# A change to a kernel

A Trainium2 kernel in raw Bass. Each change is traced through the code before it is run; then its result is given, and at the end why.

## The inputs

From the reference program:

~~~python
D_MODEL = 1024
BATCH = 1
SEQ = 512
DEPTH = 1
DEC_BATCH = 8
DEC_SEQ = 16
PAST_LEN = 1024
CHUNK = 64
CONV_W = 4
LRU_WIDTH = 1024
LRU_HEADS = 8
LRU_BLOCK = LRU_WIDTH // LRU_HEADS
LRU_C = 8.0
D_INNER = 2 * D_MODEL
SSD_HEAD_DIM = 64
SSD_HEADS = D_INNER // SSD_HEAD_DIM
SSD_GROUPS = 4
HEADS_PER_GROUP = SSD_HEADS // SSD_GROUPS
D_STATE = 128
SSD_CONV_DIM = D_INNER + 2 * SSD_GROUPS * D_STATE
N_BRANCH = 2
FFN_DIM = 2816
EPS = 1e-6
IN_COLS = 2 * LRU_WIDTH + D_INNER + SSD_CONV_DIM + SSD_HEADS + N_BRANCH * D_MODEL
kernel_name = 'hybrid_rglru_ssd_macaron_stream_step'
~~~

The reference program's inputs, by name, type and shape:

~~~text
x_prompt: float32 [1, 512, 1024]
x_sample: float32 [8, 16, 1024]
state_lru_conv: float32 [1, 8, 3, 1024]
state_lru_h: float32 [1, 8, 1024]
state_ssd_conv: float32 [1, 8, 3, 3072]
state_ssd_h: float32 [1, 8, 32, 64, 128]
norm_ffn1_g: float32 [1, 1024]
ffn1_w_up: float32 [1, 1024, 5632]
ffn1_w_down: float32 [1, 2816, 1024]
norm_mix_g: float32 [1, 1024]
w_in: float32 [1, 1024, 9248]
b_gate: float32 [1, 2048]
lru_conv_w: float32 [1, 4, 1024]
lru_conv_b: float32 [1, 1024]
lru_w_rg: float32 [1, 8, 128, 128]
lru_b_rg: float32 [1, 1024]
lru_w_ig: float32 [1, 8, 128, 128]
lru_b_ig: float32 [1, 1024]
lru_lambda: float32 [1, 1024]
ssd_conv_w: float32 [1, 4, 3072]
ssd_conv_b: float32 [1, 3072]
ssd_dt_bias: float32 [1, 32]
ssd_A_log: float32 [1, 32]
ssd_D: float32 [1, 32]
ssd_norm_g: float32 [1, 2048]
w_br_lru: float32 [1, 1024, 1024]
w_br_ssd: float32 [1, 2048, 1024]
w_out: float32 [1, 1024, 1024]
norm_ffn2_g: float32 [1, 1024]
ffn2_w_up: float32 [1, 1024, 5632]
ffn2_w_down: float32 [1, 2816, 1024]
norm_final_g: float32 [1024]
~~~

## The kernel

This version passes the check below. Parts that the changes do not touch are left out, as marked.

~~~python
from contextlib import ExitStack
import concourse.bass as bass
from concourse import mybir
F32 = mybir.dt.float32
F32R = mybir.dt.float32r
ACT = mybir.ActivationFunctionType
ALU = mybir.AluOpType
P = 128
D_MODEL = 1024
SEQ, DEC_B, DEC_L = 512, 8, 16
TOK = SEQ + DEC_B * DEC_L
HALF = TOK // 2
KT = D_MODEL // P
NT = TOK // P
FFN = 2816
FFN_GROUPS = [8, 8, 6]
HEADS, HD, NS = 32, 64, 128
GROUPS, HPG = 4, 8
PAIRS = HPG // 2
D_INNER = 2048
CONV_TILES = KT + 24
COL_GATE, COL_Z, COL_XBC, COL_DT, COL_MIX = 1024, 2048, 4096, 7168, 7200
# ... lines 23 to 27 left out
TINY = 1e-30
GELU_C, GELU_A = 0.7978845608028654, 0.044715
UP_UNITS = [2 * n for n in FFN_GROUPS]
# ... lines 31 to 45 stand in the diff
U_FFN2, O_FFN2 = U_OUT + KT, O_OUT + KT
U_END, O_FIN = U_FFN2 + FFN_UNITS, O_FFN2 + FFN_UNITS
V_SCW, V_SCB, V_LCB = 0, 96, 120
# ... lines 49 to 51 left out
SQ_FFN1, SQ_MIX, SQ_GRP, SQ_FFN2 = 0, KT, 2 * KT, 2 * KT + GROUPS * SQG
XN_FFN1, XN_MIX, XN_GRP, XN_FFN2 = 0, KT, 2 * KT, 2 * KT + GROUPS * PAIRS
LV_P, LV_Q, LV_LA, LV_IX, LV_V, LV_U0, LV_AH, LV_U1, LV_A0, LV_SCAN, LV_Y = range(1, 12)
# ... lines 55 to 73 stand in the diff
    return buf[:, bass.ds(i, 1), :].rearrange("p o n -> p (o n)")
def halves(ap):
    return ap.rearrange("p (h c) -> p h c", h=2)
def sampled(ap):
    return ap.rearrange("p (b c) -> p b c", b=DEC_B)
def layer(nc, x_prompt, x_sample, state_lru_conv, state_lru_h, state_ssd_conv, state_ssd_h,
# ... lines 80 to 85 left out
    ctx = ExitStack()
    with ctx:
        def sb(stack, name, shape, dt=F32):
            return stack.enter_context(nc.sbuf_tensor(name, shape, dt))
        s = {n: ctx.enter_context(nc.semaphore(n)) for n in SEMAPHORES}
        resid = sb(ctx, "resid", [P, KT, TOK])
        act_hi = sb(ctx, "act_hi", [P, KT, TOK], F32R)
        act_lo = sb(ctx, "act_lo", [P, KT, TOK], F32R)
# ... lines 94 to 96 left out
        ident = sb(ctx, "ident", [P, P])
        ones = sb(ctx, "ones", [P, P])
        le_mask = sb(ctx, "le_mask", [P, 2, P])
# ... lines 100 to 106 stand in the diff
        tail = sb(ctx, "tail", [P, CONV_TILES, TAIL])
        h0_lru = sb(ctx, "h0_lru", [P, KT, DEC_B])
        h_tail = sb(ctx, "h_tail", [P, KT, 1 + DEC_B])
# ... lines 110 to 133 left out
        mix = ExitStack()
# ... lines 135 to 149 left out
        with ExitStack() as sc:
            dt_x, dt_e, dt_w, dt_l, dt_row, da_row, keep, e_row = (
                sb(sc, n, [HEADS, TOK]) for n in
                ("dt_x", "dt_e", "dt_w", "dt_l", "dt_row", "da_row", "keep", "e_row"))
            with ExitStack() as lru:
                w_gates = sb(lru, "w_gates", [P, 2, P])
                xc, t_r, t_i, l_a, l_t2, l_a2, l_u, g_2, g_q, g_t, h_seq = (
# ... lines 157 to 165 stand in the diff
            lmat = sb(sc, "lmat", [P, HPG, P])
            cbm = sb(sc, "cbm", [P, P])
            b_tok = sb(sc, "b_tok", [P, P])
# ... lines 169 to 177 stand in the diff
            with ExitStack() as dc:
                m_hi = sb(dc, "m_hi", [P, HPG, P], F32R)
                m_lo = sb(dc, "m_lo", [P, HPG, P], F32R)
# ... lines 181 to 186 left out
        pu = [ctx.enter_context(nc.psum_tensor(f"pu{i}", [P, 2, 512], F32)) for i in range(2)]
        pn = [ctx.enter_context(nc.psum_tensor(f"pn{i}", [P, 2, 512], F32)) for i in range(2)]
        x_spill = nc.dram_tensor("x_spill", [P, KT * TOK], F32, kind="Internal").ap()
        e_spill = nc.dram_tensor("e_spill", [HEADS, TOK], F32, kind="Internal").ap()
# ... lines 191 to 194 left out
        def out(o):
            return pu[o % 2][:, :, 0:HALF]
        FFNS = ((U_FFN1, O_FFN1, 0, ffn1_w_up[0], ffn1_w_down[0]),
                (U_FFN2, O_FFN2, 22, ffn2_w_up[0], ffn2_w_down[0]))
        W_IN = w_in[0]
# ... lines 200 to 208 left out
        def _(sp):
            def load(k, base, per, i, src, nk=KT, wide=False):
                side = (base + k) % 2
                if not (isinstance(i, int) and base + per * i + k < 2):
                    sp.wait_ge(s["w_lo_done"], per * i + (base + k - 1))
                dst = w_raw[:, side, 0:nk, :]
                if wide:
                    dst = w_raw[:, side, :, :].rearrange("p (k two) c -> p k (two c)", two=2)
                sp.dma_start(dst, src).then_inc(s[f"w_in{side}"], 16)
            def cols(w, c, k0=0, nk=KT, width=P):
                return w[k0 * P:(k0 + nk) * P, bass.ds(c, width)].rearrange("(k p) c -> p k c", p=P)
            def load_ffn(u, o, ci, w_up, w_down, first):
                tile0 = 0
                for gi, n, uu, _, _, ud, _ in ffn_plan(u, o, ci):
# ... lines 223 to 230 left out
                    with sp.Fori(0, KT // 2) as i:
                        for k in range(2):
                            load(k, ud, 2, i, cols(w_down, i * (2 * P) + k * P, tile0, n), n)
                    tile0 += n
            for t in range(NT):
# ... lines 236 to 246 stand in the diff
                for k in range(2):
                    load(4 + k, U_GRP, GRP_UNITS, g, cols(W_IN, g * P + (COL_XBC + D_INNER + k * 512)))
# ... lines 249 to 256 left out
            sp.wait_ge(s["gate_out"], GROUPS * 64)
# ... lines 258 to 268 left out
            for t in range(NT):
# ... lines 270 to 272 left out
                if t < NT - 1:
                    sp.wait_ge(s["y_dma"], 16 * (t + 1))
            sp.wait_ge(s["y_dma"], 16 * NT)
        @block.gpsimd
        def _(pool):
            steps = [0]
            def chain(ins):
                steps[0] += 1
                ins.then_inc(s["const"], 1)
                pool.wait_ge(s["const"], steps[0])
            chain(pool.memset(ident[:, :], 0.0))
            chain(pool.affine_select(out=ident[:, :], in_=ident[:, :], compare_op=ALU.not_equal, fill=1.0,
                                     base=0, pattern=[[-1, P]], channel_multiplier=1))
            chain(pool.memset(ones[:, :], 1.0))
# ... lines 287 to 293 stand in the diff
                chain(pool.affine_select(out=gt_mask[:, m, :], in_=gt_mask[:, m, :], compare_op=ALU.is_ge,
                                         fill=0.0, base=-1, pattern=[[-1, P]], channel_multiplier=1))
            for mask, inner in ((sampled(le_mask[:, 1, :]), [[0, DEC_L]]), (sampled(gt_mask[:, 1, :]), [[0, DEC_L]]),
                                (seq_mask[:, :], [])):
                chain(pool.affine_select(out=mask, in_=mask, compare_op=ALU.is_ge, fill=0.0, base=0,
# ... lines 299 to 309 stand in the diff
            pool.memset(acc_ssd[:, 1:KT, :], 0.0).then_inc(s["acc_zero"], 1)
            def history(n, c):
                pool.wait_ge(s["conv"], n * 7 + 1)
                dst = ext[:, EXT_P:EXT].rearrange("p (b c) -> p b c", b=DEC_B)[:, :, 0:HIST]
                src = tail[:, bass.ds(c, 1), HIST:TAIL].rearrange("p o (b w) -> p (o b) w", b=DEC_B)
                pool.tensor_copy(dst, src).then_inc(s["hist_in"], 1)
            def last_rows(n, c):
                pool.wait_ge(s["ext_in"], n * 3 + 3)
                dst = tail[:, bass.ds(c, 1), :].rearrange("p o w -> p (o w)")
                pool.tensor_copy(dst[:, 0:HIST], ext[:, SEQ:EXT_P]).then_inc(s["tail_in"], 1)
                src = ext[:, EXT_P:EXT].rearrange("p (b c) -> p b c", b=DEC_B)[:, :, DEC_L:DEC_L + HIST]
                pool.tensor_copy(dst[:, HIST:TAIL].rearrange("p (b w) -> p b w", b=DEC_B), src).then_inc(s["tail_in"], 1)
                pool.wait_ge(s["tail_in"], n * 2 + 2)
            def lru_front(j):
                pool.wait_ge(s["gates_mm"], j + 1)
                pool.dma_start(w_gates[:, 0, :], lru_w_rg[0, bass.ds(j, 1)].rearrange("o i j -> i (o j)")).then_inc(s["wg_in"], 16)
                pool.dma_start(w_gates[:, 1, :], lru_w_ig[0, bass.ds(j, 1)].rearrange("o i j -> i (o j)")).then_inc(s["wg_in"], 16)
                history(j, j)
                last_rows(j, j)
            def lru_tails(j):
                pool.wait_ge(s["lru_v"], j * LV + LV_SCAN)
                dst = h_tail[:, bass.ds(j, 1), :].rearrange("p o b -> p (o b)")
# ... lines 332 to 350 stand in the diff
                        pool.dma_start(h0[qq][:, a, :, :], h_src[bass.ds(g * PAIRS + (2 * qq + a), 1)].rearrange(
                            "o r b n -> r (o b) n")).then_inc(s[f"h0_in{qq}"], 16)
# ... lines 353 to 356 left out
                    history(n, c)
                    last_rows(n, c)
# ... lines 359 to 364 stand in the diff
                        if part is da_hr:
                            col = col.bitcast(F32)
                        pool.tensor_tensor(dst[:, :, :], col.unsqueeze(2).to_broadcast([P, HPG, P]), le,
                                           ALU.mult).then_inc(s["m_built"], 1)
# ... lines 369 to 376 stand in the diff
                pool.wait_ge(s["gate_out"], g * 64 + 48)
            pool.wait_ge(s["out_free"], O_TAIL)
# ... lines 379 to 386 left out
            pool.dma_start(g_fin[:, :], norm_final_g.rearrange("(o d) -> o d", o=1).to_broadcast([P, D_MODEL])).then_inc(s["gfin"], 16)
# ... lines 388 to 390 left out
        def _(pe):
# ... lines 392 to 405 left out
            def unit(ub, ob, per_u, per_o, i, hi, lo, nk=KT, ready=None):
                pe.wait_ge(s["w_lo_done"], i * per_u + (ub + 1))
                open_out(i * per_o + ob)
                products(out(ob), ub % 2, [(t, t) for t in range(nk)], hi, lo, ready)
# ... lines 410 to 415 left out
            def ffn(u, o, ci, sq0, xn0):
                norm_sum(sq0 + KT)
                cut = ("xh_done", "xl_done", xn0, 0)
                for gi, n, uu, ou, cc, ud, od in ffn_plan(u, o, ci):
                    with pe.Fori(0, n) as i:
                        for k in range(2):
                            unit(uu + k, ou + k, 2, 2, i, act_hi, act_lo,
                                 ready=cut if gi == 0 and k == 0 else None)
# ... lines 424 to 451 left out
            def lru_gates(j):
                pe.wait_ge(s["wg_in"], j * 32 + 32)
                pe.wait_ge(s["conv"], j * 7 + 8)
                for w in range(2):
                    for h in range(2):
# ... lines 457 to 476 stand in the diff
                          start=True, stop=True)
            pe.matmul(pn[1][:, 1, 0:(NT - 1) * HEADS], ones[:, :],
# ... lines 479 to 486 stand in the diff
                def sv(t, step):
                    pe.wait_ge(s["ssd_v"], g * SV_GRP + (SV * t + step))
                def scores(t):
                    tile = slice(t * P, (t + 1) * P)
                    if t == 0:
                        pe.wait_ge(s["xb_out"], g * 6 + 6)
                    else:
                        sv(t - 1, SV_T2)
                    for q in range(PAIRS):
                        ins = pe.transpose(pn[0][:, 0, q * P:(q + 1) * P], xf[:, q, tile], ident[:, :])
                    ins.then_inc(s["ssd_p"], 1)
                    pe.transpose(pn[0][:, 1, 0:P], xf[:, PAIRS, tile], ident[:, :])
# ... lines 499 to 509 stand in the diff
                            ins = pe.matmul(pn[1][:, b, :], gt_r[:, t // (NT - 1), :],
                                            m[:, 4 * b:4 * b + 4, :].rearrange("p h l -> p (h l)"),
                                            start=(part == 0), stop=(part == 1))
                    ins.then_inc(s["ssd_p"], 1)
                def inner(t):
                    sv(t, SV_G)
                    for h in range(HPG):
                        r = HD * (h % 2)
# ... lines 518 to 539 stand in the diff
                    if t < NT - 2:
                        grp_unit(UG_Z + t + 1)
# ... lines 542 to 544 left out
                    if t == 0:
                        pe.wait_ge(s["ht_zero"], g + 1)
# ... lines 547 to 550 left out
                    ins.then_inc(s["ssd_p"], 1)
# ... lines 552 to 566 left out
                def from_states(qq):
                    for a in range(2):
                        q = 2 * qq + a
                        pe.wait_ge(s["out_free"], g * GRP_OUTS + (O_GRP + OG_OLD[qq] + a + 1))
# ... lines 571 to 575 left out
                def new_states(qq):
                    for a in range(2):
                        o = O_GRP + OG_NEW[qq] + a
# ... lines 579 to 586 stand in the diff
                old_states(0)
                gate_unit(1)
# ... lines 589 to 591 left out
                pe.wait_ge(s["bseq"], g + 1)
                new_states(0)
                from_states(1).then_inc(s["ssd_p"], 1)
# ... lines 595 to 598 left out
                for r in range(4):
                    pe.wait_ge(s["w_lo_done"], g * GRP_UNITS + (U_GRP + UG_BR + r + 1))
                    for m in range(2):
                        o = O_GRP + OG_BR + 2 * r + m
                        open_out(g * GRP_OUTS + o)
                        products(out(o), (U_GRP + UG_BR + r) % 2, [(k, 2 * k + m) for k in range(PAIRS)], yn_hi, yn_lo,
                                 ready=("xh_done", "xl_done", g * PAIRS + XN_GRP, 0)
                                 if r == 0 and m == 0 else None)
            with pe.Fori(0, KT // 2) as i:
                for m in range(2):
                    unit(U_MRG + m, O_MRG + m, 2, 2, i, yl_hi, yl_lo,
                         ready=("yl_hi_done", "yl_lo_done", 0, 0) if m == 0 else None)
# ... lines 611 to 621 left out
            with pe.Fori(0, KT // 2) as i:
                for k in range(2):
                    unit(U_OUT + k, O_OUT + k, 2, 2, i, act_hi, act_lo,
                         ready=("mh_done", "ml_done", 0, 0) if k == 0 else None)
# ... lines 626 to 634 left out
        def _(act):
# ... lines 636 to 639 left out
            def take(u, o, per_u, per_o, i):
                act.wait_ge(s["out_ready"], i * per_o + (o + 1))
                cut_weights(u + 2, per_u, i)
# ... lines 643 to 658 left out
            def ffn(u, o, ci, n_norm, xn0, final):
# ... lines 660 to 663 left out
                for gi, n, uu, ou, cc, ud, od in ffn_plan(u, o, ci):
# ... lines 665 to 670 left out
                    last = final and gi == len(FFN_GROUPS) - 1
# ... lines 672 to 677 left out
            rows = [(ssd_conv_w[0].rearrange("w (k p) -> (w k) p", p=P), 0, 0),
# ... lines 679 to 684 left out
            for src, t, r in rows:
                act.dma_start(vec_rows[r:r + src.shape[0], t, :], src).then_inc(s["params"], 16)
            act.dma_start(hist_rows[:, 0:D_MODEL], state_lru_conv[0].rearrange("b w c -> (b w) c")).then_inc(s["params"], 16)
            act.dma_start(hist_rows[:, D_MODEL:], state_ssd_conv[0].rearrange("b w c -> (b w) c")).then_inc(s["params"], 16)
            act.dma_start(h0_rows[:, :], state_lru_h[0]).then_inc(s["params"], 16)
# ... lines 690 to 696 stand in the diff
            def lru_decay():
                lam = vec[:, V_LAM:V_LAM + KT]
# ... lines 699 to 710 left out
            def to_ext(o, per_o, i, n):
                act.wait_ge(s["hist_in"], n + 2)
                act.activation(ext[:, HIST:HIST + HALF], pu[o % 2][:, 0, 0:HALF], ACT.Copy).then_inc(s["ext_in"], 1)
                act.activation(ext[:, HIST + HALF:EXT_P], pu[o % 2][:, 1, 0:SEQ - HALF], ACT.Copy).then_inc(s["ext_in"], 1)
                act.activation(ext[:, EXT_P:EXT].rearrange("p (b c) -> p b c", b=DEC_B)[:, :, HIST:],
                               sampled(pu[o % 2][:, 1, SEQ - HALF:HALF]), ACT.Copy).then_inc(s["ext_in"], 1)
            def lru_front(j):
                take(U_LRU, O_LRU, 2, 2, j)
                to_ext(O_LRU, 2, j, j)
            def lru_head(j, last=False):
                def lv(step):
# ... lines 722 to 730 stand in the diff
                lv(LV_P)
                act.activation(halves(t_i[:, :]), pn[1][:, :, 0:HALF], ACT.Tanh, scale=0.5,
                               bias=v(j + V_BI)).then_inc(s["lru_a"], 1)
                lv(LV_Q)
                act.activation(g_t[:, :], g_q[:, :], ACT.Tanh, scale=GELU_C).then_inc(s["lru_a"], 1)
                lv(LV_LA)
                act.activation(l_a[:, :], t_r[:, :], ACT.Exp).then_inc(s["lru_a"], 1)
                act.activation(l_t2[:, :], t_r[:, :], ACT.Tanh).then_inc(s["lru_a"], 1)
                la(LA_A)
                act.activation(l_a2[:, :], l_a[:, :], ACT.Square).then_inc(s["lru_a"], 1)
                if not last:
# ... lines 742 to 750 stand in the diff
            act.wait_ge(s["dt_a"], 1)
            act.activation(dt_e[:, :], dt_e[:, :], ACT.Exp, scale=-1.0).then_inc(s["dt_a"], 1)
            act.activation(head_vec[:, 2:3], head_vec[:, 1:2], ACT.Exp).then_inc(s["dt_a"], 1)
            act.wait_ge(s["dt_v"], 4)
# ... lines 755 to 765 stand in the diff
                    k = UG_Z + q
                    take(U_GRP + k, O_GRP + k, GRP_UNITS, GRP_OUTS, g)
                    act.wait_ge(s["out_free"], g * GRP_OUTS + (O_GRP + k))
                    act.activation(halves(rtmp[:, :]), out(O_GRP + k), ACT.Tanh, scale=0.5).then_inc(s["z_th"], 1)
# ... lines 770 to 790 left out
                for t in range(NT):
                    act.wait_ge(s["ssd_p"], g * SP_GRP + (SP * t + SP_CB))
                    act.activation(b_tok[:, :], pn[0][:, 1, 0:P], ACT.Copy).then_inc(s["ssd_a"], 1)
                    act.wait_ge(s["ssd_p"], g * SP_GRP + (SP * t + SP_SEG))
                    act.activation(lmat[:, :, :].rearrange("p (b h) l -> p b (h l)", b=2), pn[1][:, :, :],
                                   ACT.Exp).then_inc(s["ssd_a"], 1)
# ... lines 797 to 800 left out
                    else:
                        for k in range(PAIRS):
                            act.wait_ge(s["yz"], g * SQG + (k + 1))
# ... lines 804 to 811 stand in the diff
                        act.dma_start(hp_dst[:, bass.ds(g * PAIRS, PAIRS), :], hp_rows[:, :, :]).then_inc(s["hp_out"], 16)
                for qq in range(2):
                    for a in range(2):
                        act.wait_ge(s["out_free"], g * GRP_OUTS + (O_GRP + OG_NEW[qq] + a + 1))
# ... lines 816 to 853 left out
        def _(dve):
            def stt(dst, a, scalar, b, op0, op1):
                return dve.scalar_tensor_tensor(out=dst, in0=a, scalar=scalar, in1=b, op0=op0, op1=op1)
# ... lines 857 to 861 left out
            def take(u, o, per_u, per_o, i, ahead=True):
                if ahead:
                    cut_weights(u + 2, per_u, i)
                dve.wait_ge(s["out_ready"], i * per_o + (o + 1))
# ... lines 866 to 894 left out
            def ffn(u, o, ci, n_norm, xn0, gain, final):
# ... lines 896 to 898 left out
                for gi, n, uu, ou, cc, ud, od in ffn_plan(u, o, ci):
# ... lines 900 to 905 left out
                        dve.tensor_tensor(halves(ff_h[:, :]), halves(ff_a[:, :]), out(ou + 1), ALU.mult).then_inc(s["out_free"], 1)
# ... lines 907 to 909 left out
                    last = final and gi == len(FFN_GROUPS) - 1
# ... lines 911 to 946 left out
            dve.tensor_copy(gt_r[:, :, :], gt_mask[:, :, :]).then_inc(s["gtr"], 1)
# ... lines 948 to 959 left out
            dve.tensor_copy(h0_lru[:, :, :].rearrange("p k b -> p (k b)"), pu[1][:, 1, 0:KT * DEC_B]).then_inc(s["out_free"], 1)
# ... lines 961 to 963 left out
            def convolve(dst, n, per_o, i, o, w, step, bias):
                dve.wait_ge(s["ext_in"], n * 3 + 3)
                es_ = ext[:, EXT_P:EXT].rearrange("p (b c) -> p b c", b=DEC_B)
                dp, ds = dst[:, 0:SEQ], sampled(dst[:, SEQ:TOK])
                dve.tensor_scalar(dp, ext[:, 0:SEQ], v(w), v(bias), ALU.mult, ALU.add).then_inc(s["out_free"], 1)
                dve.tensor_scalar(ds, es_[:, :, 0:DEC_L], v(w), v(bias), ALU.mult, ALU.add).then_inc(s["conv"], 1)
                for k in range(1, 4):
                    if k == 1:
                        dve.wait_ge(s["out_free"], i * per_o + (o + 1))
                    else:
                        dve.wait_ge(s["conv"], n * 7 + (2 * k - 1))
                    stt(dp, ext[:, k:k + SEQ], v(w + step * k), dp, ALU.mult, ALU.add).then_inc(s["conv"], 1)
                    dve.wait_ge(s["conv"], n * 7 + 2 * k)
                    stt(ds, es_[:, :, k:k + DEC_L], v(w + step * k), ds, ALU.mult, ALU.add).then_inc(s["conv"], 1)
            def lru_front(j):
                take(U_LRU, O_LRU, 2, 2, j)
                convolve(xc, j, 2, j, O_LRU, j + V_LCW, KT, j + V_LCB)
            def lru_head(j, last=False):
                def lv(step):
                    dve.wait_ge(s["lru_v"], j * LV + step)
                def la(step):
# ... lines 985 to 991 stand in the diff
                lv(LV_P)
                done(dve.tensor_tensor(halves(g_q[:, :]), halves(g_q[:, :]), out(O_LRU + r), ALU.mult))
                la(LA_TI)
                done(dve.tensor_scalar(t_r[:, :], t_r[:, :], 1.0, lru_c[:, bass.ds(j, 1)], ALU.add, ALU.mult))
                done(stt(t_i[:, :], t_i[:, :], 1.0, xc[:, :], ALU.add, ALU.mult))
                la(LA_TG)
                stt(halves(g_t[:, :]), halves(g_t[:, :]), 1.0, out(O_LRU + r), ALU.add, ALU.mult).then_inc(s["out_free"], 1)
                la(LA_A2)
                done(stt(l_t2[:, :], l_a2[:, :], 1.0, l_t2[:, :], ALU.add, ALU.mult))
                if not last:
                    lv(LV_IX)
                    lru_front(j + 1)
                la(LA_SQ)
                done(stt(l_u[:, :], t_i[:, :], 0.5, l_u[:, :], ALU.mult, ALU.mult))
                a0, u0 = l_a[:, SEQ:TOK:DEC_L], l_u[:, SEQ:TOK:DEC_L]
                done(dve.tensor_tensor(l_ah[:, :], a0, h0_lru[:, bass.ds(j, 1), :].rearrange("p o b -> p (o b)"), ALU.mult))
                lv(LV_AH)
                done(dve.tensor_tensor(u0, u0, l_ah[:, :], ALU.add))
                done(dve.memset(a0, 0.0))
                lv(LV_A0)
                dve.wait_ge(s["htail_in"], j * 2 + 1)
                done(dve.tensor_tensor_scan(h_seq[:, :], l_a[:, :], l_u[:, :], 0.0, ALU.mult, ALU.add))
# ... lines 1014 to 1022 stand in the diff
            chained("dt_v", 0, dve.memset(keep[:, 0:SEQ:P], 0.0), 2)
            chained("dt_v", 0, dve.memset(keep[:, SEQ:TOK:DEC_L], 0.0), 3)
            dve.wait_ge(s["dt_a"], 3)
            chained("dt_v", 0, dve.tensor_scalar(dt_w[:, :], dt_e[:, :], 1.0, None, ALU.add), 4)
            chained("dt_v", 0, dve.tensor_scalar(dt_row[:, :], dt_w[:, :], -1.0, TINY, ALU.add, ALU.add), 5)
            chained("dt_v", 0, dve.reciprocal(dt_row[:, :], dt_row[:, :]), 6)
            dve.wait_ge(s["dt_a"], 4)
            chained("dt_v", 0, stt(dt_l[:, :], dt_l[:, :], TINY, dt_e[:, :], ALU.add, ALU.mult), 7)
            chained("dt_v", 0, dve.tensor_tensor(dt_l[:, :], dt_l[:, :], dt_row[:, :], ALU.mult), 8)
            chained("dt_v", 0, stt(dt_row[:, :], dt_x[:, :], 0.0, dt_l[:, :], ALU.max, ALU.add), 9)
# ... lines 1033 to 1041 stand in the diff
            lru_head(KT - 1, True)
            with dve.Fori(0, GROUPS) as g:
                def done(ins):
                    ins.then_inc(s["ssd_v"], 1)
                def sp_(t, step):
                    dve.wait_ge(s["ssd_p"], g * SP_GRP + (SP * t + step))
                def sa(t, step):
# ... lines 1049 to 1054 stand in the diff
                    k = UG_Z + q
                    take(U_GRP + k, O_GRP + k, GRP_UNITS, GRP_OUTS, g)
                    dve.wait_ge(s["z_th"], g * PAIRS + (q + 1))
                    stt(halves(sz[:, q, :]), halves(rtmp[:, :]), 1.0, out(O_GRP + k), ALU.add, ALU.mult).then_inc(s["out_free"], 1)
                def gate(f):
                    take(U_GRP + UG_MIX + f, O_GRP + OG_MIX[f], GRP_UNITS, GRP_OUTS, g)
                    dve.wait_ge(s["gate_th"], g * 4 + (f + 1))
                    dve.tensor_scalar(gate_buf[f], gate_buf[f], 1.0, None, ALU.add).then_inc(s["out_free"], 1)
                for k in range(PAIRS + 2):
                    take(U_GRP + k, O_GRP + k, GRP_UNITS, GRP_OUTS, g)
                    c = g * PAIRS + k if k < PAIRS else g + (16 + 4 * (k - PAIRS))
# ... lines 1066 to 1073 stand in the diff
                    sp_(t, SP_CB)
                    sa(t, SA_BT)
                    done(dve.tensor_tensor(cbm[:, :], pn[0][:, 1, P:2 * P], le_mask[:, t // (NT - 1), :], ALU.mult))
# ... lines 1077 to 1086 left out
                    else:
                        def old_states(qq):
                            for a in range(2):
                                o = O_GRP + OG_OLD[qq] + a
                                dve.wait_ge(s["out_ready"], g * GRP_OUTS + (o + 1))
                                dve.tensor_copy(h0_t[:, a, :, :].rearrange("p (c b) n -> p c (b n)", c=2),
                                                pu[o % 2][:, :, :]).then_inc(s["out_free"], 1)
# ... lines 1094 to 1100 stand in the diff
                            for a in range(2):
                                o = O_GRP + OG_NEW[qq] + a
                                dve.wait_ge(s["out_ready"], g * GRP_OUTS + (o + 1))
                                dve.wait_ge(s["hs_step"], g * 4 + (2 * qq + a + 1))
# ... lines 1105 to 1110 stand in the diff
                            dve.tensor_tensor(xf[:, q, 0:SEQ], xf[:, q, 0:SEQ], sz[:, q, 0:SEQ], ALU.mult).then_inc(s["yz"], 1)
                        clear_sum(g + 2)
# ... lines 1113 to 1115 left out
                        old_states(1)
                        new_states(0)
# ... lines 1118 to 1126 stand in the diff
                    if t < NT - 1:
                        done(dve.tensor_tensor(ht[:, :, :], ht[:, :, :], per_head(e_tot[:, t, bass.ds(g * HPG, HPG)]), ALU.mult))
                        sv(t, SV_H0)
                        sp_(t, SP_ST)
# ... lines 1131 to 1138 stand in the diff
                        dve.tensor_copy(hp_rows[:, :, :].rearrange("p q n -> p (q n)"), pn[1][:, 1, :]).then_inc(s["hp_cp"], 1)
                sv(NT - 1, SV_Y_LAST)
                ys = xf[:, 0:PAIRS, SEQ:TOK]
                dve.tensor_tensor(ys, ys, sz[:, :, SEQ:TOK], ALU.mult).then_inc(s["yz"], 1)
                dve.wait_ge(s["sq_done"], g * SQG + (SQ_GRP + SQG))
                sampled_sum = rvar[:, SEQ:TOK]
                for q in range(PAIRS):
                    ins = dve.tensor_tensor(sampled_sum, sampled_sum, squares[:, 0, q * P:(q + 1) * P], ALU.add)
# ... lines 1147 to 1162 left out
                        dve.tensor_tensor(acc, acc, out(o), ALU.add).then_inc(s["out_free"], 1)
# ... lines 1164 to 1175 left out
                    dve.tensor_tensor(halves(m_a[:, :]), halves(gates[:, m, 0:TOK]), out(O_MRG + m), ALU.mult).then_inc(s["out_free"], 1)
# ... lines 1177 to 1186 left out
                dve.tensor_copy(dst.rearrange("p (b c) -> p b c", b=2), pu[o % 2][0:rows_, :, :]).then_inc(s["out_free"], 1)
# ... lines 1188 to 1194 left out
                        halves(feature_tile(x_res, i * 2 + k)), ALU.mult, ALU.add).then_inc(s["out_free"], 1)
# ... lines 1196 to 1236 left out
~~~

## The check

Each version is built for the chip and then run in the instruction-level simulator with its race detector on. The run must end, and the outputs must be finite and agree with the reference within bounds. A version can fail by a data race, a semaphore race, a deadlock, NaN or inf, wrong values, a read of memory that it has not written, or a refusal by the build. The simulator fills memory that was never written with NaN and refuses most reads of bytes that still belong to an earlier tile.

## Change 1, to the kernel above

~~~diff
--- before.py
+++ after.py
@@ -31,15 +31,15 @@
 FFN_UNITS = sum(UP_UNITS) + 8 * len(FFN_GROUPS)
 PRE_OUTS = 2 + 2 * NT
 U_FFN1, O_FFN1 = 0, PRE_OUTS
-U_LRU, O_LRU = U_FFN1 + FFN_UNITS, O_FFN1 + FFN_UNITS
-U_DT, O_DT = U_LRU + 2 * KT - 1, O_LRU + 2 * KT - 1
+U_DT, O_DT = U_FFN1 + FFN_UNITS, O_FFN1 + FFN_UNITS
+U_LRU, O_LRU = U_DT + 1, O_DT + 1
 GRP_UNITS, GRP_OUTS = 18, 30
 UG_Z, UG_MIX, UG_BR = 6, 10, 14
 OG_Z = 6
 OG_MIX = (10, 13, 20, 21)
 OG_OLD, OG_NEW = (11, 14), (16, 18)
 OG_BR = 22
-U_GRP, O_GRP = U_DT + 2, O_DT + 2
+U_GRP, O_GRP = U_LRU + 2 * KT, O_LRU + 2 * KT
 U_MRG, O_MRG = U_GRP + GROUPS * GRP_UNITS, O_GRP + GROUPS * GRP_OUTS
 O_TAIL, TAIL_OUTS = O_MRG + KT, 5
 U_OUT, O_OUT = U_MRG + KT, O_TAIL + TAIL_OUTS
@@ -55,19 +55,20 @@
 LV = 11
 LA_G2, LA_TR, LA_TI, LA_TG, LA_A, LA_T2, LA_A2, LA_SQ = range(1, 9)
 LA = 8
-SA_BT, SA_L, SA_ES = 1, 2, 3
-SA = 3
+SA_BT, SA_L = 1, 2
+SA = 2
 SV_CBM, SV_XD, SV_XDD, SV_G, SV_T1, SV_T2, SV_H0, SV_H1, SV_Y = range(1, 10)
 SV, SV_Y_LAST = 9, 7
 SV_GRP = 4 * SV + SV_Y_LAST
-SP_XT, SP_CB, SP_SEG, SP_YD, SP_E, SP_YO, SP_ST = range(1, 8)
-SP, SP_GRP = 7, 4 * 7 + 6
+SP_XT, SP_CB, SP_SEG, SP_YD, SP_YO, SP_ST = range(1, 7)
+SP, SP_GRP = 6, 4 * 6 + 5
+ES_PER = ((NT + 1) // 2 * 32, NT // 2 * 32)
 DT_V, DT_A = 16, 8
-N_PARAMS, N_CONST = 17, 18
+N_PARAMS, N_CONST = 19, 17
 SEMAPHORES = """const xin0 xin1 xin2 xin3 xin4 params w_in0 w_in1 w_hi_done w_lo_done out_ready out_free
 sq_clear sq_done sq_part sq_added sq_summed ln_ready rs_act rs_step xn_done xh_done xl_done ff_th ff_hi ff_lo start_v start_a
-hist_in ext_in conv tail_in wg_in gates_mm lru_v lru_a htail_in spill e_out eg_in
-dt_v dt_a dt_p gtr xb_th xb_out z_th eq_mm eq_cp m_built ht_zero ssd_p ssd_a ssd_v bseq
+hist_in ext_in conv tail_in wg_in gates_mm lru_v lru_a htail_in spill e_out es_in0 es_in1
+dt_v dt_a dt_p gtr xb_th xb_out z_th m_built ht_zero ssd_p ssd_a ssd_v bseq
 h0_in0 h0_in1 hs_step hs_out hp_mm hp_cp hp_out yz acc_zero gate_th gate_out gate_in0 gate_in1 mg_b mg_v yl_hi_done yl_lo_done
 mh_done ml_done reload tails_out gfin fin_a fin_v y_dma""".split()
 def feature_tile(buf, i):
@@ -100,7 +101,8 @@
         gt_mask = sb(ctx, "gt_mask", [P, 2, P])
         gt_r = sb(ctx, "gt_r", [P, 2, P], F32R)
         seq_mask = sb(ctx, "seq_mask", [P, DEC_B])
-        sel = sb(ctx, "sel", [HPG, PAIRS, P])
+        half_mask = sb(ctx, "half_mask", [P, DEC_B // 2])
+        d_skip = sb(ctx, "d_skip", [P, GROUPS * PAIRS])
         vec = sb(ctx, "vec", [P, 240])
         lam_t = sb(ctx, "lam_t", [P, 8, KT])
         lru_c = sb(ctx, "lru_c", [P, KT])
@@ -157,9 +159,6 @@
                     sb(lru, n, [P, TOK]) for n in
                     ("xc", "t_r", "t_i", "l_a", "l_t2", "l_a2", "l_u", "g_2", "g_q", "g_t", "h_seq"))
                 l_ah = sb(lru, "l_ah", [P, DEC_B])
-        e_g = sb(mix, "e_g", [HPG, TOK])
-        d_g = sb(mix, "d_g", [HPG, 1])
-        eq = sb(mix, "eq", [P, PAIRS * (DEC_B + 1)])
         xf = sb(mix, "xf", [P, PAIRS + 2, TOK])
         sz = sb(mix, "sz", [P, PAIRS, TOK])
         with ExitStack() as sc:
@@ -169,9 +168,9 @@
             xd = sb(sc, "xd", [P, HPG, HD])
             xdd = sb(sc, "xdd", [P, HPG, HD])
             ht = sb(sc, "ht", [P, HPG, HD])
-            b_seq = sb(sc, "b_seq", [P, DEC_B, NS])
+            b_seq = sb(sc, "b_seq", [P, DEC_B // 2, NS])
             h0_t = sb(sc, "h0_t", [P, 2, DEC_B, NS])
-            es = sb(sc, "es", [P, PAIRS * P])
+            es = sb(sc, "es", [P, 2, PAIRS, P])
             y_t = sb(sc, "y_t", [P, PAIRS, P])
             hp_rows = sb(sc, "hp_rows", [P, PAIRS, NS])
             h0_a = sb(sc, "h0_a", [P, 2, DEC_B, NS])
@@ -236,11 +235,10 @@
                 src = x_prompt[0, t * P:(t + 1) * P, :] if t < NT - 1 else x_sample.rearrange("b l d -> (b l) d")
                 sp.dma_start(x_rows[:, t, :], src).then_inc(s[f"xin{t}"], 16)
             load_ffn(*FFNS[0], True)
-            with sp.Fori(0, KT - 1) as j:
+            load(0, U_DT, 1, 0, cols(W_IN, COL_DT))
+            with sp.Fori(0, KT) as j:
                 for k in range(2):
                     load(k, U_LRU, 2, j, cols(W_IN, j * P + k * COL_GATE))
-            for k, c in enumerate(((KT - 1) * P, COL_DT, (KT - 1) * P + COL_GATE)):
-                load(k, U_LRU, 2, KT - 1, cols(W_IN, c))
             with sp.Fori(0, GROUPS) as g:
                 for k in range(PAIRS):
                     load(k, U_GRP, GRP_UNITS, g, cols(W_IN, g * 512 + (COL_XBC + k * P)))
@@ -287,7 +285,6 @@
             chain(pool.memset(le_mask[:, :, :], 1.0))
             chain(pool.memset(gt_mask[:, :, :], 1.0))
             chain(pool.memset(seq_mask[:, :], 1.0))
-            chain(pool.memset(sel[:, :, :], 0.0))
             for m in range(2):
                 chain(pool.affine_select(out=le_mask[:, m, :], in_=le_mask[:, m, :], compare_op=ALU.is_ge,
                                          fill=0.0, base=0, pattern=[[1, P]], channel_multiplier=-1))
@@ -299,11 +296,9 @@
                                          pattern=[[-DEC_L, DEC_B]] + inner, channel_multiplier=1))
                 chain(pool.affine_select(out=mask, in_=mask, compare_op=ALU.is_ge, fill=0.0, base=DEC_L - 1,
                                          pattern=[[DEC_L, DEC_B]] + inner, channel_multiplier=-1))
-            v4 = sel[:, :, :].rearrange("h q (two p) -> h q two p", two=2)
-            chain(pool.affine_select(out=v4, in_=v4, compare_op=ALU.not_equal, fill=1.0, base=0,
-                                     pattern=[[-2, PAIRS], [-1, 2], [0, HD]], channel_multiplier=1))
+            chain(pool.tensor_tensor(half_mask[:, :], seq_mask[:, 0:DEC_B // 2], seq_mask[:, DEC_B // 2:], ALU.add))
             assert steps[0] == N_CONST, steps
-            pool.wait_ge(s["out_free"], O_LRU)
+            pool.wait_ge(s["out_free"], O_DT)
             pool.dma_start(x_spill, resid[:, :, :].rearrange("p k t -> p (k t)")).then_inc(s["spill"], 16)
             pool.memset(ext[:, 0:HIST], 0.0).then_inc(s["hist_in"], 1)
             pool.memset(acc_ssd[:, 0, :], 0.0).then_inc(s["htail_in"], 1)
@@ -332,19 +327,24 @@
                 pool.tensor_copy(dst[:, 0:1], h_seq[:, SEQ - 1:SEQ]).then_inc(s["htail_in"], 1)
                 pool.tensor_copy(dst[:, 1:1 + DEC_B], h_seq[:, SEQ + DEC_L - 1:TOK:DEC_L]).then_inc(s["htail_in"], 1)
             lru_front(0)
+            pool.wait_ge(s["dt_a"], 5)
+            pool.dma_start(e_spill, e_row[:, :]).then_inc(s["e_out"], 16)
             with pool.Fori(0, KT - 1) as j:
                 lru_front(j + 1)
                 lru_tails(j)
             lru_tails(KT - 1)
             pool.wait_ge(s["dt_v"], DT_V)
             pool.wait_ge(s["dt_a"], DT_A)
-            pool.dma_start(e_spill, e_row[:, :]).then_inc(s["e_out"], 16)
             pool.wait_ge(s["e_out"], 16)
+            pool.wait_ge(s["lru_v"], KT * LV)
             with pool.Fori(0, GROUPS) as g:
                 pool.wait_ge(s["out_free"], g * GRP_OUTS + O_GRP)
-                pool.dma_start(e_g[:, :], e_spill[bass.ds(g * HPG, HPG), :]).then_inc(s["eg_in"], 16)
-                with nc.allow_non_contiguous_dma(reason="one number per head"):
-                    pool.dma_start(d_g[:, :], ssd_D[0, bass.ds(g * HPG, HPG)].rearrange("(h o) -> h o", o=1)).then_inc(s["eg_in"], 16)
+                def load_decay(t):
+                    rows = e_spill[bass.ds(g * HPG, HPG), t * P:(t + 1) * P].rearrange("(q two) c -> two q c", two=2)
+                    for two in range(2):
+                        pool.dma_start(es[two * HD:(two + 1) * HD, t % 2, :, :],
+                                       rows[two:two + 1].to_broadcast([HD, PAIRS, P])).then_inc(s[f"es_in{t % 2}"], 16)
+                load_decay(0)
                 pool.memset(ht[:, :, :], 0.0).then_inc(s["ht_zero"], 1)
                 def load_state(qq):
                     for a in range(2):
@@ -359,6 +359,7 @@
                 for t in range(NT):
                     if t > 0:
                         pool.wait_ge(s["ssd_p"], g * SP_GRP + (SP * (t - 1) + SP_SEG))
+                        load_decay(t)
                     le = le_mask[:, t // (NT - 1), :].unsqueeze(1).to_broadcast([P, HPG, P])
                     for part, dst in ((da_hr, m_hi), (da_lo, m_lo)):
                         col = part[:, t, bass.ds(g * HPG, HPG)]
@@ -369,8 +370,8 @@
                 pool.wait_ge(s["ssd_p"], g * SP_GRP + (SP * (NT - 1) + SP_SEG))
                 load_state(1)
                 pool.wait_ge(s["ssd_a"], g * (SA * NT) + (SA * (NT - 1) + SA_BT))
-                pool.tensor_tensor(b_seq[:, :, :], b_tok[:, :].unsqueeze(1).to_broadcast([P, DEC_B, NS]),
-                                   seq_mask[:, :].unsqueeze(2).to_broadcast([P, DEC_B, NS]),
+                pool.tensor_tensor(b_seq[:, :, :], b_tok[:, :].unsqueeze(1).to_broadcast([P, DEC_B // 2, NS]),
+                                   half_mask[:, :].unsqueeze(2).to_broadcast([P, DEC_B // 2, NS]),
                                    ALU.mult).then_inc(s["bseq"], 1)
                 pool.wait_ge(s["hs_out"], g * 64 + 64)
                 pool.wait_ge(s["hp_out"], g * 16 + 16)
@@ -457,20 +458,22 @@
                         ins = pe.matmul(pn[w][:, h, 0:HALF], w_gates[:, w, :], xc[:, h * HALF:(h + 1) * HALF],
                                         start=True, stop=True)
                 ins.then_inc(s["gates_mm"], 1)
-            with pe.Fori(0, KT - 1) as j:
+            def lru_pair(j):
                 for k in range(2):
-                    unit(U_LRU + k, O_LRU + k, 2, 2, j, act_hi, act_lo,
-                         ready=("xh_done", "xl_done", XN_MIX, 0) if k == 0 else None)
+                    unit(U_LRU + k, O_LRU + k, 2, 2, j, act_hi, act_lo)
                 lru_gates(j)
-            for k in range(3):
-                unit(U_LRU + k, O_LRU + k, 2, 2, KT - 1, act_hi, act_lo)
-            pe.wait_ge(s["conv"], 7 * KT + 1)
+            unit(U_DT, O_DT, 1, 1, 0, act_hi, act_lo, ready=("xh_done", "xl_done", XN_MIX, 0))
+            lru_pair(0)
+            unit(U_LRU, O_LRU, 2, 2, 1, act_hi, act_lo)
             pe.wait_ge(s["dt_v"], 12)
+            pe.wait_ge(s["lru_a"], LA_TI)
             for kind, row in enumerate((dt_row, da_row)):
                 for t in range(NT):
                     c = (kind * NT + t) * HEADS
                     ins = pe.transpose(pn[0][:, 0, c:c + HEADS], row[:, t * P:(t + 1) * P], ident[0:HEADS, 0:HEADS])
             ins.then_inc(s["dt_p"], 1)
+            unit(U_LRU + 1, O_LRU + 1, 2, 2, 1, act_hi, act_lo)
+            pe.wait_ge(s["gtr"], 1)
             pe.wait_ge(s["dt_v"], 14)
             for t in range(NT):
                 pe.matmul(pn[1][:, 0, t * HEADS:(t + 1) * HEADS], gt_mask[:, t // (NT - 1), :], da_col[:, t, :],
@@ -479,8 +482,9 @@
                       da_col[:, 0:NT - 1, :].rearrange("p t h -> p (t h)"),
                       start=True, stop=True).then_inc(s["dt_p"], 1)
             pe.wait_ge(s["dt_a"], DT_A)
-            lru_gates(KT - 1)
-            pe.wait_ge(s["gtr"], 1)
+            lru_gates(1)
+            with pe.Fori(2, KT) as j:
+                lru_pair(j)
             with pe.Fori(0, GROUPS) as g:
                 def grp_unit(k, nk=KT):
                     unit(U_GRP + k, O_GRP + k, GRP_UNITS, GRP_OUTS, g, act_hi, act_lo)
@@ -499,11 +503,9 @@
                     pe.matmul(pn[0][:, 1, P:2 * P], xf[:, PAIRS, tile], xf[:, PAIRS + 1, tile],
                               start=True, stop=True).then_inc(s["ssd_p"], 1)
                     pe.wait_ge(s["m_built"], g * (2 * NT) + (2 * t + 2))
-                    if t == 0:
-                        pe.wait_ge(s["eq_cp"], g + 1)
-                    elif t < NT - 1:
+                    if 0 < t < NT - 1:
                         sv(t - 1, SV_H1)
-                    else:
+                    elif t == NT - 1:
                         pe.wait_ge(s["hp_cp"], g + 1)
                     for b in range(2):
                         for part, m in enumerate((m_hi, m_lo)):
@@ -518,22 +520,10 @@
                         ins = pe.matmul(pn[0][r:r + HD, 0, (h // 2) * P:(h // 2 + 1) * P], xd[:, h, :], lmat[:, h, :],
                                         start=True, stop=True)
                     ins.then_inc(s["ssd_p"], 1)
-                    for q in range(PAIRS):
-                        ins = pe.matmul(pn[1][:, 0, q * P:(q + 1) * P], sel[:, q, :], e_g[:, t * P:(t + 1) * P],
-                                        start=True, stop=True)
-                    ins.then_inc(s["ssd_p"], 1)
                 def gate_unit(f):
                     unit(U_GRP + UG_MIX + f, O_GRP + OG_MIX[f], GRP_UNITS, GRP_OUTS, g, act_hi, act_lo)
                 for k in range(PAIRS + 2):
                     grp_unit(k)
-                pe.wait_ge(s["eg_in"], g * 32 + 32)
-                for q in range(PAIRS):
-                    c = q * (DEC_B + 1)
-                    pe.matmul(pn[1][:, 0, c:c + DEC_B], sel[:, q, :], e_g[:, SEQ + DEC_L - 1:TOK:DEC_L],
-                              start=True, stop=True)
-                    ins = pe.matmul(pn[1][:, 0, c + DEC_B:c + DEC_B + 1], sel[:, q, :], d_g[:, :],
-                                    start=True, stop=True)
-                ins.then_inc(s["eq_mm"], 1)
                 grp_unit(UG_Z)
                 for t in range(NT - 1):
                     scores(t)
@@ -579,8 +569,9 @@
                         open_out(g * GRP_OUTS + o)
                         q = 2 * qq + a
                         for b in range(2):
-                            ins = pe.matmul(pu[o % 2][:, b, :], xdd[:, 2 * q:2 * q + 2, :].rearrange("p h d -> p (h d)"),
-                                            b_seq[:, 4 * b:4 * b + 4, :].rearrange("p b n -> p (b n)"),
+                            rows = slice(b * HD, (b + 1) * HD)
+                            ins = pe.matmul(pu[o % 2][:, b, :], xdd[rows, 2 * q:2 * q + 2, :].rearrange("p h d -> p (h d)"),
+                                            b_seq[rows, :, :].rearrange("p b n -> p (b n)"),
                                             start=True, stop=True)
                         ins.then_inc(s["out_ready"], 1)
                 scores(NT - 1)
@@ -690,7 +681,11 @@
             with nc.allow_non_contiguous_dma(reason="one number per head"):
                 act.dma_start(head_vec[:, 0:1], ssd_dt_bias[0].rearrange("(h o) -> h o", o=1)).then_inc(s["params"], 16)
                 act.dma_start(head_vec[:, 1:2], ssd_A_log[0].rearrange("(h o) -> h o", o=1)).then_inc(s["params"], 16)
-            assert len(rows) + 5 == N_PARAMS
+                by_pair = ssd_D[0].rearrange("(q two) -> two q", two=2)
+                for two in range(2):
+                    act.dma_start(d_skip[two * HD:(two + 1) * HD, :],
+                                  by_pair[two:two + 1].to_broadcast([HD, GROUPS * PAIRS])).then_inc(s["params"], 16)
+            assert len(rows) + 7 == N_PARAMS
             act.wait_ge(s["const"], N_CONST)
             cut_weights(0, 2, 0)
             cut_weights(1, 2, 0)
@@ -722,9 +717,8 @@
                     act.wait_ge(s["lru_v"], j * LV + step)
                 def la(step):
                     act.wait_ge(s["lru_a"], j * LA + step)
-                r = 2 if last else 1
-                take(U_LRU + r, O_LRU + r, 2, 2, j)
-                act.activation(halves(g_2[:, :]), out(O_LRU + r), ACT.Square).then_inc(s["lru_a"], 1)
+                take(U_LRU + 1, O_LRU + 1, 2, 2, j)
+                act.activation(halves(g_2[:, :]), out(O_LRU + 1), ACT.Square).then_inc(s["lru_a"], 1)
                 act.wait_ge(s["gates_mm"], j + 2)
                 act.activation(halves(t_r[:, :]), pn[0][:, :, 0:HALF], ACT.Tanh, scale=0.5,
                                bias=v(j + V_BR)).then_inc(s["lru_a"], 1)
@@ -742,9 +736,6 @@
                     lru_front(j + 1)
                 lv(LV_V)
                 act.activation(l_u[:, :], l_t2[:, :], ACT.Sqrt, scale=-1.0).then_inc(s["lru_a"], 1)
-            lru_front(0)
-            with act.Fori(0, KT - 1) as j:
-                lru_head(j)
             take(U_DT, O_DT, 1, 1, 0)
             act.wait_ge(s["out_free"], O_DT + 1)
             act.activation(dt_e[:, :], dt_x[:, :], ACT.Abs).then_inc(s["dt_a"], 1)
@@ -755,11 +746,15 @@
             act.activation(dt_l[:, :], dt_w[:, :], ACT.Ln).then_inc(s["dt_a"], 1)
             act.wait_ge(s["dt_v"], 12)
             act.activation(e_row[:, :], e_row[:, :], ACT.Exp).then_inc(s["dt_a"], 1)
+            lru_front(0)
+            lru_head(0)
             act.wait_ge(s["dt_v"], 14)
             act.activation(da_hr[:, :, :], da_col[:, :, :], ACT.Copy).then_inc(s["dt_a"], 1)
             act.wait_ge(s["dt_p"], 2)
             act.activation(dd_col[:, :, :].rearrange("p t h -> p (t h)"), pn[1][:, 0, 0:NT * HEADS], ACT.Exp).then_inc(s["dt_a"], 1)
             act.activation(e_tot[:, :, :].rearrange("p t h -> p (t h)"), pn[1][:, 1, 0:(NT - 1) * HEADS], ACT.Exp).then_inc(s["dt_a"], 1)
+            with act.Fori(1, KT - 1) as j:
+                lru_head(j)
             lru_head(KT - 1, True)
             with act.Fori(0, GROUPS) as g:
                 def silu_z(q):
@@ -804,8 +799,6 @@
                             square_tile(g * SQG + (SQ_GRP + k), k % 2, xf[:, k, 0:SEQ])
                         gate(1)
                         gate_store(1)
-                    act.wait_ge(s["ssd_p"], g * SP_GRP + (SP * t + SP_E))
-                    act.activation(es[:, :], pn[1][:, 0, :], ACT.Copy).then_inc(s["ssd_a"], 1)
                     if t == NT - 2:
                         gate_store(0)
                         act.wait_ge(s["hp_cp"], g + 1)
@@ -985,7 +978,7 @@
                     dve.wait_ge(s["lru_a"], j * LA + step)
                 def done(ins):
                     ins.then_inc(s["lru_v"], 1)
-                r = 2 if last else 1
+                r = 1
                 take(U_LRU + r, O_LRU + r, 2, 2, j)
                 la(LA_G2)
                 done(dve.tensor_scalar(g_q[:, :], g_2[:, :], GELU_A, 1.0, ALU.mult, ALU.add))
@@ -1014,9 +1007,6 @@
                 lv(LV_SCAN)
                 dve.wait_ge(s["out_free"], j * 2 + (O_LRU + r + 1))
                 done(stt(feature_tile(resid, j), g_t[:, :], 0.5, h_seq[:, :], ALU.mult, ALU.mult))
-            lru_front(0)
-            with dve.Fori(0, KT - 1) as j:
-                lru_head(j)
             take(U_DT, O_DT, 1, 1, 0)
             dve.tensor_scalar(halves(dt_x[:, :]), out(O_DT)[0:HEADS], head_vec[:, 0:1], None, ALU.add).then_inc(s["out_free"], 1)
             chained("dt_v", 0, dve.memset(keep[:, :], 1.0), 1)
@@ -1033,9 +1023,13 @@
             chained("dt_v", 0, dve.tensor_scalar(head_vec[:, 3:4], head_vec[:, 2:3], -1.0, None, ALU.mult), 10)
             chained("dt_v", 0, dve.tensor_scalar(da_row[:, :], dt_row[:, :], head_vec[:, 3:4], None, ALU.mult), 11)
             chained("dt_v", 0, dve.tensor_tensor_scan(e_row[:, :], keep[:, :], da_row[:, :], 0.0, ALU.mult, ALU.add), 12)
+            lru_front(0)
+            lru_head(0)
             dve.wait_ge(s["dt_p"], 1)
             chained("dt_v", 0, dve.tensor_copy(dt_col[:, :, :].rearrange("p t h -> p (t h)"), pn[0][:, 0, 0:NT * HEADS]), 13)
             chained("dt_v", 0, dve.tensor_copy(da_col[:, :, :].rearrange("p t h -> p (t h)"), pn[0][:, 0, NT * HEADS:2 * NT * HEADS]), 14)
+            with dve.Fori(1, KT - 1) as j:
+                lru_head(j)
             dve.wait_ge(s["dt_a"], DT_A)
             chained("dt_v", 0, dve.tensor_tensor(da_lo[:, :, :], da_col[:, :, :], da_hr[:, :, :].bitcast(F32), ALU.subtract), 15)
             chained("dt_v", 0, dve.tensor_tensor(dd_col[:, :, :], dd_col[:, :, :], dt_col[:, :, :], ALU.mult), 16)
@@ -1049,6 +1043,8 @@
                     dve.wait_ge(s["ssd_a"], g * (SA * NT) + (SA * t + step))
                 def sv(t, step):
                     dve.wait_ge(s["ssd_v"], g * SV_GRP + (SV * t + step))
+                def decay_in(t):
+                    dve.wait_ge(s[f"es_in{t % 2}"], g * ES_PER[t % 2] + (t // 2 + 1) * 32)
                 def per_head(ap):
                     return ap.unsqueeze(2).to_broadcast([P, HPG, HD])
                 def silu_z(q):
@@ -1066,8 +1062,6 @@
                     convolve(xf[:, k, :], g * 6 + (KT + k), GRP_OUTS, g, O_GRP + k, c + V_SCW, 24, c + V_SCB)
                     dve.wait_ge(s["xb_th"], g * 6 + (k + 1))
                     stt(xf[:, k, :], rtmp[:, :], 1.0, xf[:, k, :], ALU.add, ALU.mult).then_inc(s["xb_out"], 1)
-                dve.wait_ge(s["eq_mm"], g + 1)
-                dve.tensor_copy(eq[:, :], pn[1][:, 0, 0:PAIRS * (DEC_B + 1)]).then_inc(s["eq_cp"], 1)
                 silu_z(0)
                 for t in range(NT):
                     tile = slice(t * P, (t + 1) * P)
@@ -1094,7 +1088,7 @@
                         def decay_states(qq):
                             for a in range(2):
                                 q = 2 * qq + a
-                                dec = eq[:, q * (DEC_B + 1):q * (DEC_B + 1) + DEC_B]
+                                dec = es[:, t % 2, q, DEC_L - 1:P:DEC_L]
                                 dve.tensor_tensor(h0[qq][:, a, :, :], h0[qq][:, a, :, :],
                                                   dec.unsqueeze(2).to_broadcast([P, DEC_B, NS]), ALU.mult).then_inc(s["hs_step"], 1)
                         def new_states(qq):
@@ -1105,6 +1099,7 @@
                                 hv = h0[qq][:, a, :, :].rearrange("p (c b) n -> p c (b n)", c=2)
                                 dve.tensor_tensor(hv, hv, pu[o % 2][:, :, :], ALU.add).then_inc(s["out_free"], 1)
                         old_states(0)
+                        decay_in(t)
                         decay_states(0)
                         sv(NT - 2, SV_Y)
                         for q in range(PAIRS):
@@ -1118,9 +1113,9 @@
                         decay_states(1)
                         new_states(1)
                     sp_(t, SP_YO)
-                    sa(t, SA_ES)
+                    decay_in(t)
                     yv = y_t[:, :, :].rearrange("p q l -> p (q l)")
-                    done(dve.tensor_tensor(yv, pn[0][:, 1, :], es[:, :], ALU.mult))
+                    done(dve.tensor_tensor(yv, pn[0][:, 1, :], es[:, t % 2, :, :].rearrange("p q l -> p (q l)"), ALU.mult))
                     sv(t, SV_T1)
                     done(dve.tensor_tensor(yv, yv, pn[0][:, 0, :], ALU.add))
                     sv(t, SV_T2)
@@ -1131,8 +1126,7 @@
                         hv = ht[:, :, :].rearrange("p h d -> p (h d)")
                         done(dve.tensor_tensor(hv, hv, pn[1][:, 1, :], ALU.add))
                     for q in range(PAIRS):
-                        c = q * (DEC_B + 1) + DEC_B
-                        ins = stt(xf[:, q, tile], xf[:, q, tile], eq[:, c:c + 1], y_t[:, q, :], ALU.mult, ALU.add)
+                        ins = stt(xf[:, q, tile], xf[:, q, tile], d_skip[:, bass.ds(g * PAIRS + q, 1)], y_t[:, q, :], ALU.mult, ALU.add)
                     done(ins)
                     if t == NT - 2:
                         dve.wait_ge(s["hp_mm"], g + 1)
~~~

### Trace

1. The diff in order:
 - Numbering: DT moves ahead of LRU; U_GRP and O_GRP are re-derived.
 - SA goes to 2, SP to 6, ES_PER is added, N_PARAMS=19, N_CONST=17; eq/eg semaphores go, es_in0/es_in1 come.
 - Buffers: sel, e_g, d_g, eq go; half_mask and d_skip come; b_seq halves and es doubles.
 - SP load order; Pool constants, early e_spill store, load_decay into es, half-size b_seq.
 - PE: DT unit first, dt work between LRU units, no sel matmuls, new_states with 64-row operands.
 - ACT: d_skip DMAs, dt chain before lru_front(0), es copy removed.
 - DVE: same reorder, decay_in, es and d_skip as operands.

2. Numbering. FFN_UNITS = 44+24 = 68 and PRE_OUTS = 12, so U_DT=68, O_DT=80, U_LRU=69, O_LRU=81, U_GRP=85, O_GRP=97. Formerly U_LRU=68, U_DT=83, U_GRP=85, so the group base is unchanged. Last LRU trip j=7 is units 83 and 84, outs 95 and 96, meeting the group with no gap. ACT cuts ahead: DT cuts 70, then 71, 72, 73, through lru_head(7) cutting 86. FFN1's last two takes cut 68 and 69. SP loads 68 after `w_lo_done` 67, then 69 onward: the same order.

3. Can the reordered start deadlock? PE runs 68, 69, 70, gates(0), 71, then waits dt_v 12 and lru_a 3. DVE reaches 12 before lru_front(0), helped by ACT's dt_a 1 to 5. Unit 71 needs its weights cut in take(U_LRU, j=0), which both ACT and DVE make in lru_front(0). ACT's lru_front(1), inside lru_head(0), needs out 83, which is unit 71, issued before the transposes. Pool waits dt_a 5 before lru_front(1), and ACT reaches 5 before lru_front(0). Unit 72 needs the cut in lru_head(0) and out 82 freed at LA_TG. DVE then waits dt_p 1, already issued; PE waits dt_v 14; ACT waits dt_p 2; PE waits dt_a 8. No cycle.

4. PSUM in that stretch. The transposes write pn[0], read by ACT's t_r; the matmuls write pn[1], read by t_i. `pe.wait_ge(s["lru_a"], LA_TI)` is 3, after both reads. gates(1) overwrites pn[0] after dt_v 14 (DVE's copies) and pn[1] after dt_a: Abs 1, Exp 2 and 3, Ln 4, e_row 5, da_hr 6, dd_col 7, e_tot 8 = DT_A. For j≥2, conv j*7+8 follows LV_IX of j-1, which follows both gate reads. Each bank has a completed reader before reuse.

5. out_free in lru_head: with r=1 the last wait is 14+83 = 97, exactly O_GRP; for j=0 it is 83, after out 82 is freed. Pool's first wait, O_DT=80, equals the former O_LRU. The line ordering the resid spill before DVE overwrites resid is left out; resid's first overwrite still comes at the end of lru_head(0), so the diff does not advance it within the LRU work.

6. Constants. Two chained steps go (sel memset and select), one comes, 18 to 17. half_mask adds two [P,4] SBUF slices on Pool, each step waiting on const. Parameters: 12 rows plus 7 is 19. d_skip at pair g*4+q, half two, holds head 2(g*4+q)+two, covering all 128 partitions in two DMAs. The exact params wait is left out; it is governed by N_PARAMS.

7. Does the es DMA land on live LRU bytes? After the dt rows, the LRU scope is w_gates 0–1024, then 2560 each. The later tensors: lmat to 4096, cbm 4608, b_tok 5120, xd 7168, xdd 9216, ht 11264, b_seq 13312, h0_t 21504, es 21504–25600. es therefore covers g_q (21504–24064) and part of g_t (24064–26624). h_seq starts at 26624, so Pool's own tail copies are not under it. g_t's last read is the LV_Y instruction, and `pool.wait_ge(s["lru_v"], KT * LV)` covers that completion, with ACT's g_q read earlier. ht lies over l_a, also closed by this wait.

8. es slot reuse. load_decay(1) uses slot 1. load_decay(2) uses slot 0 after SP_SEG of t=1; PE reached that through `sv(t - 1, SV_H1)`, value 8, while the es read is SV_T1, value 5. t=3 follows H1 of t=1, and t=4 follows H1 of t=2. For the next group, slot 0 waits out_free at the next group base, increments DVE makes after its t=4 reads. No slot is overwritten early.

9. es semaphores. Slot 0 gets t=0,2,4: 3*32=96; slot 1 gets t=1,3: 64; this matches ES_PER. decay_in thresholds are 32, 64, 96 and 32, 64. Could a later DMA's partial counts satisfy an earlier wait, as the Trainium skill's page on DMA warns? The later load starts only after T1 of the earlier use, so that wait has passed. The two DMAs of one load are waited at their full sum.

10. es contents. e_spill is stored after dt_a 5, the exponential, and reloaded after e_out 16. Row g*8+2q+two goes to partition half two, pair q, as sel selected. At t=4 columns 15, 31, …, 127 are the eight sample ends, the old eq values. decay_in(4) precedes decay_states(0).

11. Group counts. PE increments ssd_p XT, CB, SEG, YD, YO, ST, six; the last tile has five: 29 = SP_GRP. ACT makes two per tile; Pool's b_seq wait is 9 within 10. The removed eq_cp wait guarded pn[1] at t=0: for g=0 ACT's gate read precedes DVE's xb_out; later, lmat's read precedes SV_G and thus xb_out, and hp_cp guarded the other bank. b_tok and lmat rewrites still wait on SP_CB and SP_SEG, behind PE's earlier reads.

12. new_states. half_mask is 1 where p is in sample b or b+4; samples 0–3 occupy rows 0–63, samples 4–7 rows 64–127. Operands are [64,128] and [64,512], output [128,512], one bank. The PSUM page of the Trainium skill forbids different row tiles in one bank at once; here rows 0 go to bank half 0 and rows 64 to half 1, and pu alternates behind open_out. Start partitions 0 and 64 are legal row positions. The sum equals the masked 128-row product.

13. Space: sel, e_g, d_g and eq are dropped, b_seq's 2048 bytes offset es's growth, so the total falls. The riskiest new access is the es DMA over old LRU bytes and reused slots, closed by the lru_v wait and SV_H1 through SP_SEG. No fault follows from the printed lines; the remaining doubt is the left-out spill and parameter waits. A pass is forecast.

Verdict before the run: it passes the check (chance of passing: 84 in 100).

### Result

The version failed with a data race.

~~~text
RaceCondition: Single-core race (core 0)
WRITE(es) without proper synchronization with prior op READ(h_seq) which is Pool instruction #82, but this WRITE is only synchronized with Pool instructions through #81. The current op is SDMA packets on SWDGE queue 0 (qPoolDynamic) engines 0,1,2,3,4,5,6,7,8,9,10,11,12,13,14,15 (#18 on engine 0).
Prior Instruction I-765 :  PL TensorCopy wait:S[lru_v]>=87 out=[dt.float32@h_tail_set+63:[[72, 128], [1, 1]]] in=[dt.float32@h_seq_set+511:[[640, 128], [1, 1]]]  update:S[htail_in]++1
Current Instruction I-787 :  PL DMACopy out=[dt.float32@es_set:[[1024, 64], [128, 4], [1, 128]], R64[Pool_bcreg0_lo:Pool_bcreg0_hi]] in=[dt.float32@e_spill_set:R[Pool_tmp_785][[0, 64], [1280, 4], [1, 128]], R64[Pool_bcreg0_lo:Pool_bcreg0_hi]] queue=qPoolDynamic mode=Copy oob_is_err=True cce_op=AluOpType.bypass single_packet=False ant_dge_precooked=False  update:S[es_in0]+=16
~~~

## Trying a fix

The message sets the `es` DMA I-787, whose wait shows through `es_in0`, against Pool copy I-765, which reads `h_seq` element 511 and updates `htail_in`. Its `lru_v` 87 is 7*11+10, so it belongs to `lru_tails(KT - 1)`. `xf` and `sz` replace the closed dt scope: relative to that base, `h_seq` starts at 20480+1024+10*2560=47104, and the new `es`, after the halved `b_seq` and `h0_t`, also starts at 47104. Slot 0 ends with element 511; slot 1 covers the second copy's elements. `pool.wait_ge(s["lru_v"], KT * LV)` proves DVE's reads only, and Pool issue order does not prove its copies complete. `load_decay(0)` set this off. The repair waits for both copies: `htail_in` reaches 1+2*KT=17. One wait before the group loop covers both slots.

~~~diff
--- before.py
+++ after.py
@@ -338,4 +338,5 @@
             pool.wait_ge(s["e_out"], 16)
             pool.wait_ge(s["lru_v"], KT * LV)
+            pool.wait_ge(s["htail_in"], 2 * KT + 1)
             with pool.Fori(0, GROUPS) as g:
                 pool.wait_ge(s["out_free"], g * GRP_OUTS + O_GRP)
~~~

The initial memset gives `htail_in` one and eight calls of `lru_tails` give sixteen, all issued before the new wait, so 17 is reachable and proves both final copies. Every `es` load follows it, while `lru_v` still covers the other engines' reads. No space or count changes. Slot reuse stays closed through `SV_H1`; the remaining risk is a group-loop fault that the first one hid, perhaps at a left-out line. Chance of passing: 85 in 100.

The patched version passed the check.

The run confirms that the wait for 17 on `htail_in` closes the reported race and uncovers no second fault; the patched version was not run on a chip. It cures the fault and keeps the whole change, giving up the overlap of the last tail copies with group 0's Pool setup. Two wordings are false: "whose wait shows through `es_in0`" (the DMA increments it), and "proves DVE's reads only" (its waits on `lru_a` carry ACT's reads too).

## Why change 1 failed

To the race detector, Pool's issue order alone proves nothing about a copy's completion, here to the DMA. The Trainium skill's GPSIMD page agrees: completion gates only what waits on the instruction's semaphore. DVE's own `dve.wait_ge(s["htail_in"], j * 2 + 1)` reaches only 15 at the last tile, so nothing carried the last copies' completion to the DMA. Before the change no Pool DMA wrote these bytes: `es` lay past `h_seq`, and ACT wrote it.

On a chip. Whether a chip would corrupt `h_tail` was not run.

The trace in hindsight. Step 7 went wrong. It asked the right question, whether the DMA lands on live LRU bytes, and answered "h_seq starts at 26624, so Pool's own tail copies are not under it". It placed `lmat` at the base of the LRU scope, as if the dt rows stayed below both and `xf` and `sz` took nothing. The printed hunk shows `xf = sb(mix, ...)` and `sz = sb(mix, ...)` followed by a second `with ExitStack() as sc:`, which shifts the later tensors 5120 bytes up against the LRU rows. So `ht` lies over `l_a2`, not `l_a`, and `g_q` and `g_t` lie under `h0_t`, not `es`.

In the passing kernel, by the same count, `h0_t` covered `h_seq`, and DVE wrote it in `old_states`, late in the group.

Step 13 inherited the error in calling the `lru_v` wait a closure. Step 3 has a slip that decides nothing: DVE needs ACT's `dt_a` only up to 4 to reach `dt_v` 12, since ACT makes the fifth increment after its own wait for `dt_v` 12.

To carry over. When a DMA takes over the writing of a buffer in a reused scope, compute both scopes' offsets from their common base, and check that the completion of each earlier access to those bytes, including those of the issuing engine itself, reaches the DMA through a semaphore wait or an explicit drain, either directly or through another engine's waits.
